# A change to a kernel

A Trainium2 kernel in raw Bass. Each change is traced through the code before it is run; then its result is given, and at the end why.

## The inputs

From the reference program:

~~~python
D_MODEL = 1024
BATCH = 1
SEQ = 512
DEPTH = 2
DEC_BATCH = 8
DEC_SEQ = 4
PAST_LEN = 2048
PAGE_SIZE = 128
N_META = 16
BLOCK = 128
META_PAD = BLOCK - N_META
CHUNK_A = 128
CHUNK_C = 64
H_A = 4
DK_A = 128
DV_A = 128
H_B = 8
DH_B = 64
H_C = 4
DK_C = 128
DV_C = 256
GATE_RANK = 16
GATE_TAU = 16.0
SB_BIAS_INIT = -6.5
D_FF = 4 * D_MODEL
N_EVEN = (DEPTH + 1) // 2
N_ODD = DEPTH // 2
MIX_EVEN = H_A * DV_A + H_B * DH_B
MIX_ODD = H_C * DV_C
EVEN_SPLITS = (H_A * DK_A, H_A * DK_A, H_A * DV_A, H_A * DV_A, H_A, H_A, H_B * DH_B, H_B * DH_B, H_B * DH_B)
ODD_SPLITS = (H_C * DK_C, H_C * DK_C, H_C * DV_C, H_C * DV_C, GATE_RANK)
EVEN_IN = sum(EVEN_SPLITS)
ODD_IN = sum(ODD_SPLITS)
EPS = 1e-6
kernel_name = "hybrid_mlstm_stickbreak_gla_decode_step"
f32 = jnp.float32
_drawn_inputs = setup_inputs
def setup_inputs(seed: int = 0) -> dict:
    key = jax.random.key(seed)
    ks = jax.random.split(key, 24)
    n_pages = PAST_LEN // PAGE_SIZE
    n_pool = (DEC_BATCH * n_pages * 5) // 4
    nrm = jax.random.normal
    page_table = jax.random.permutation(ks[8], n_pool)[:DEC_BATCH * n_pages].reshape(DEC_BATCH, n_pages).astype(jnp.int32)
    b_gate_even = jnp.concatenate([0.1 * nrm(ks[12], (N_EVEN, H_A)), 3.0 + 0.1 * nrm(ks[13], (N_EVEN, H_A))], axis=-1)
    return {
        "x_prompt": nrm(ks[0], (BATCH, SEQ, D_MODEL), f32),
        "x_sample": nrm(ks[1], (DEC_BATCH, DEC_SEQ, D_MODEL), f32),
        "cache_sb_k": nrm(ks[2], (N_EVEN, n_pool, PAGE_SIZE, H_B, DH_B), f32),
        "cache_sb_v": nrm(ks[3], (N_EVEN, n_pool, PAGE_SIZE, H_B, DH_B), f32),
        "state_mlstm_c": nrm(ks[4], (N_EVEN, DEC_BATCH, H_A, DK_A, DV_A), f32),
        "state_mlstm_n": nrm(ks[5], (N_EVEN, DEC_BATCH, H_A, DK_A), f32),
        "state_mlstm_m": nrm(ks[6], (N_EVEN, DEC_BATCH, H_A), f32),
        "state_gla_s": 0.1 * nrm(ks[7], (N_ODD, DEC_BATCH, H_C, DK_C, DV_C), f32),
        "page_table": page_table,
        "meta_tokens": nrm(ks[9], (N_META, D_MODEL), f32),
        "norm_gains": 1.0 + 0.02 * nrm(ks[10], (DEPTH, 4, D_MODEL), f32),
        "w_in_even": nrm(ks[11], (N_EVEN, D_MODEL, EVEN_IN), f32) * D_MODEL ** -0.5,
        "b_gate_even": b_gate_even,
        "b_sb_even": SB_BIAS_INIT + 0.3 * nrm(ks[23], (N_EVEN, H_B), f32),
        "g_head_even": 1.0 + 0.02 * nrm(ks[14], (N_EVEN, H_A * DV_A), f32),
        "w_out_even": nrm(ks[15], (N_EVEN, MIX_EVEN, D_MODEL), f32) * MIX_EVEN ** -0.5,
        "w_in_odd": nrm(ks[16], (N_ODD, D_MODEL, ODD_IN), f32) * D_MODEL ** -0.5,
        "w_gate_up_odd": nrm(ks[17], (N_ODD, GATE_RANK, H_C * DK_C), f32) * GATE_RANK ** -0.5,
        "b_gate_up_odd": 0.1 * nrm(ks[18], (N_ODD, H_C * DK_C), f32),
        "g_head_odd": 1.0 + 0.02 * nrm(ks[19], (N_ODD, H_C * DV_C), f32),
        "w_out_odd": nrm(ks[20], (N_ODD, MIX_ODD, D_MODEL), f32) * MIX_ODD ** -0.5,
        "w_up": nrm(ks[21], (DEPTH, D_MODEL, D_FF), f32) * D_MODEL ** -0.5,
        "w_down": nrm(ks[22], (DEPTH, D_FF, D_MODEL), f32) * D_FF ** -0.5,
    }
def setup_inputs(seed=0):
    import zlib
    import numpy as np
    out = dict(_drawn_inputs(seed))
    spreads = {}
    factors = {}
    for name, (base, spread) in spreads.items():
        noise = np.random.default_rng([zlib.crc32(name.encode()), seed]).standard_normal(out[name].shape)
        drawn = base * np.exp(spread * noise) if base else spread * noise
        out[name] = __import__('jax').numpy.asarray(drawn.astype(out[name].dtype))
    for name, factor in factors.items():
        out[name] = (out[name] * factor).astype(out[name].dtype)
    return out
~~~

## The kernel

This version passes the check below. Parts that the changes do not touch are left out, as marked.

~~~python
from contextlib import ExitStack
import numpy as np
import concourse.bass as bass
from concourse import mybir
D = 1024
P = 128
KB = D // P
SEQ, N_META, DEC_B, DEC_T = 512, 16, 8, 4
N_SAMP = DEC_B * DEC_T
N_TOK = SEQ + N_SAMP + N_META
HALF = N_TOK // 2
N_TILE = SEQ // P
SAMP0, META0 = SEQ, SEQ + N_SAMP
T4 = N_SAMP + N_META
H_A, H_B, H_C = 4, 8, 4
DH_B = 64
DV_C = 256
# ... lines 18 to 20 left out
N_EVEN_BLK = 28
QA, KA, VA, OA, QB, KBB, VB = range(0, 28, 4)
N_ODD_BLK = 24
QC, KC, VC, RC = 0, 4, 8, 16
# ... lines 25 to 70 left out
class Own:
    def __init__(self, eng, sem):
        self.eng, self.sem, self.n, self.loop, self.per = eng, sem, 0, 0, 0
    def link(self, ins):
        self.n += 1
        ins.then_inc(self.sem, 1)
        self.eng.wait_ge(self.sem, self.loop + self.n)
# ... lines 78 to 82 left out
def build(nc, x, weights, w_gate, w_gdn, w_gup, k_cache, v_cache, pages, c_in, gla_in, m_in, gains, g_even, g_odd,
# ... lines 84 to 88 left out
    with ctx:
# ... lines 90 to 94 left out
        ROW = N_TOK * 4
# ... lines 96 to 113 left out
        pj = at("pj", o_pj, [P, N_EVEN_BLK, N_TOK])
# ... lines 115 to 122 left out
        bsb = at("bsb", o_s + 352, [P, H_B])
# ... lines 124 to 133 left out
        ident = cst[:, C_ID:C_ID + P]
        ones = cst[:, C_ONE:C_ONE + P]
        after = cst[:, C_U:C_U + P]
        strict = cst[:, C_SBM:C_SBM + P]
        ps = ctx.enter_context(nc.psum_tensor("ps", [P, 8, 512], f32))
# ... lines 139 to 184 left out
        WZ = 1280
        WA = WZ + SEQ + N_META
        z = at("z", o, [P, WA]); o += 4 * WA
        lz = at("lz", o, [P, WA]); o += 4 * WA
        sp = at("sp", o, [P, WA]); o += 4 * WA
        qz = at("qz", o, [P, 2, N_TOK]); o += 2 * ROW
        assert o <= o_pj + 16 * ROW
        o = o_xn
        kP = at("kP", o, [P, N_TOK]); o += ROW
        vF = at("vF", o, [P, N_TOK]); o += ROW
        vP = at("vP", o, [P, 5, P]); o += 2560
        vnew = at("vnew", o, [N_SAMP, 4, P])
        outm = at("outm", o, [P, 4 * P]); o += 2048
# ... lines 198 to 201 left out
        bh = at("bh", o, [P, 2]); o += 32
        assert o <= o_raw
        KOFF = [0, 512, 896, 1152]
        own = None
# ... lines 206 to 211 left out
        S = {n: sem(n) for n in NAMES}
# ... lines 213 to 215 left out
        CREDIT = 16
# ... lines 217 to 234 left out
        COLS = [slice(0, HALF), slice(HALF, N_TOK)]
        def proj_pe(pe, name):
            s0, n0 = SLAB0[name], PJ0[name]
            with pe.Fori(0, NS[name] // 2) as i:
                for par in range(2):
                    pe.wait_ge(S["lo"], i * 2 + (s0 + par + 3))
                    for f in range(2):
                        for h in range(2):
                            bank = 4 * par + 2 * f + h
                            pe.wait_ge(S[("pj_act", "pj_dve")[h]], i * 4 + (2 * n0 + 2 * par + f + 1 + CREDIT - 4))
# ... lines 245 to 248 left out
        def proj_act(act, name):
            s0, n0 = SLAB0[name], PJ0[name]
            with act.Fori(0, NS[name] // 2) as i:
                for par in range(2):
                    act.wait_ge(S["pj_done"], i * 8 + (4 * (n0 + par) + CREDIT))
                    split_hi(act, i + (s0 + par + 1) // 2, 1 - par)
                    for f in range(2):
                        act.wait_ge(S["pj_done"], i * 8 + (4 * (n0 + par) + 2 * f + 1 + CREDIT))
                        act.activation(pj[:, bass.ds(i * 4 + (2 * par + f), 1), COLS[0]], ps[:, 4 * par + 2 * f, 0:HALF],
                                       ACT.Copy).then_inc(S["pj_act"], 1)
        def proj_dve(dve, name):
            s0, n0 = SLAB0[name], PJ0[name]
            with dve.Fori(0, NS[name] // 2) as i:
                for par in range(2):
                    split_lo(dve, i + (s0 + par + 1) // 2, 1 - par)
                    for f in range(2):
                        dve.wait_ge(S["pj_done"], i * 8 + (4 * (n0 + par) + 2 * f + 2 + CREDIT))
# ... lines 266 to 271 left out
        def mlp_pe(pe, L):
            s0, d0, u0 = SLAB0[f"mlp{L}"], 128 * L + CREDIT, 64 * L
            with pe.Fori(0, MLP_GROUPS) as g:
                for par in range(2):
                    pe.wait_ge(S["lo"], g * 4 + (s0 + par + 3))
                    for f in range(2):
                        for h in range(2):
                            j = 4 * par + 2 * f + h
                            pe.wait_ge(S["d_dve"], g * 16 + (d0 - 8 + j + 1))
# ... lines 281 to 284 left out
                for par in range(2):
                    pe.wait_ge(S["lo"], g * 4 + (s0 + par + 5))
                    for h in range(2):
                        if par == 0:
                            pe.wait_ge(S["u_lo"], g * 8 + (u0 + 9 + h))
                        for d in range(4):
# ... lines 291 to 293 left out
                            else:
                                pe.wait_ge(S["d_dve"], g * 16 + (d0 + j + 1))
# ... lines 296 to 299 left out
        def mlp_act(act, L):
            s0, d0, u0 = SLAB0[f"mlp{L}"], 128 * L + CREDIT, 64 * L
            def group(g, last=False):
                for par in range(2):
# ... lines 304 to 308 left out
                    for f in range(2):
                        for h in range(2):
                            j = 4 * par + 2 * f + h
                            act.wait_ge(S["up_done"], g * 8 + (u0 + j + 1))
                            act.wait_ge(S["u_lo"], g * 8 + (u0 + j + 1))
# ... lines 314 to 325 left out
        def mlp_dve(dve, L):
            s0, d0, u0 = SLAB0[f"mlp{L}"], 128 * L + CREDIT, 64 * L
            own.link(dve.memset(pj[:, 0:8, :], 0.0))
            def group(g, last=False):
                for par in range(2):
                    split_lo(dve, g * 2 + (s0 + par + 1) // 2, 1 - par)
                    for f in range(2):
                        for h in range(2):
# ... lines 334 to 336 left out
                            dve.tensor_tensor(dlo[:, 2 * par + f, COLS[h]], rsq[:, h],
                                              dhi[:, 2 * par + f, COLS[h]].bitcast(f32), ALU.subtract)\
                               .then_inc(S["u_lo"], 1)
                split_lo(dve, g * 2 + (s0 + 2) // 2, 1)
                for par in range(2):
                    if par == 1 and not last:
                        split_lo(dve, g * 2 + (s0 + 4) // 2, 0)
                    for h in range(2):
                        for d in range(4):
                            dve.wait_ge(S["dn_done"], g * 16 + (d0 + 8 * par + 4 * h + d + 1))
                            y = pj[:, 4 * par + d, COLS[h]]
                            dve.tensor_tensor(y, ps[:, 4 * h + d, 0:HALF], y, ALU.add).then_inc(S["d_dve"], 1)
# ... lines 349 to 375 left out
        def prenorm_dve(dve, n, L, g, q):
            for h in range(2):
                dve.wait_ge(S["n_rs"], 2 * n + h + 1)
                for k in range(KB):
                    ins = dve.scalar_tensor_tensor(xn[:, k, COLS[h]], hT[:, k, COLS[h]], gn[:, L, g, k:k + 1],
                                                   rstd[:, h], ALU.mult, ALU.mult)
                ins.then_inc(S["n_xn"], 1)
# ... lines 383 to 388 left out
        def postnorm_dve(dve, n, L, g):
            for h in range(2):
                dve.wait_ge(S["n_rs"], 2 * n + h + 1)
                for k in range(KB):
                    ins = dve.scalar_tensor_tensor(xn[:, k, COLS[h]], pj[:, k, COLS[h]], gn[:, L, g, k:k + 1],
# ... lines 394 to 396 left out
        def split_mix_act(act, q, parts):
            for src, dst in parts:
                act.activation(xhi[:, dst:dst + 4, :], pj[:, src:src + 4, :], ACT.Copy).then_inc(S["n_hi"], 1)
# ... lines 400 to 433 left out
        def rows_dve(dve):
# ... lines 435 to 462 left out
            own.link(dve.tensor_copy(chunk(R_WK, 0, SEQ), chunk(R_RM, 0, SEQ)[:, :, P - 1:P].to_broadcast([H_A, 4, P])))
            own.link(dve.tensor_copy(samp(R_WK), samp(R_RM)[:, :, DEC_T - 1:DEC_T].to_broadcast([H_A, DEC_B, DEC_T])))
            own.link(dve.tensor_copy(rows[:, R_WK, META0:N_TOK], rows[:, R_RM, N_TOK - 1:N_TOK].to_broadcast([H_A, N_META])))
# ... lines 466 to 474 left out
            own.link(dve.tensor_copy(mst[:, :], rows[:, R_M, SAMP0 + DEC_T - 1:META0:DEC_T]))
            dve.sem_inc(S["gts_ok"], 1)
        def rows_pe(pe):
            pe.wait_ge(S["r_e"], 3)
            for c in range(5):
                n = P if c < 4 else T4
                for q, r in enumerate((R_W, R_A, R_WK, R_T)):
                    mm = pe.transpose(ps[0:n, 0, 16 * c + 4 * q:16 * c + 4 * q + 4], rows[:, r, P * c:P * c + n],
                                      ident[0:H_A, 0:H_A])
# ... lines 484 to 486 left out
        def mlstm_dve(dve):
            dve.wait_ge(S["c0ld"], 16)
            with dve.Fori(0, H_A) as i:
                own.start(i, 26)
                dve.tensor_copy(qkv[:, 0, :], pj[:, bass.ds(i + QA, 1), :].rearrange("p a n -> p (a n)"))
                dve.tensor_scalar(qkv[:, 1, :], pj[:, bass.ds(i + KA, 1), :].rearrange("p a n -> p (a n)"),
                                  float(P) ** -0.5, None, ALU.mult)
                dve.tensor_copy(qkv[:, 2, :], pj[:, bass.ds(i + VA, 1), :].rearrange("p a n -> p (a n)"))
                dve.tensor_copy(selh[:, :], cst[0:H_A, bass.ds(i * P + C_SEL, P)])
                dve.tensor_copy(ghc[:, :], gev[:, bass.ds(i, 1)])
                own.link(dve.tensor_copy(gh[:, :, :], gts[:, :, :].rearrange("p c (q h) -> p c q h", h=4)
                                         [:, :, :, bass.ds(i, 1)].rearrange("p c q h -> p c (q h)")))
                dve.tensor_copy(qm[:, :].rearrange("p (s c) -> p s c", c=36)[:, :, 0:4],
                                qkv[:, 0, SAMP0:META0].rearrange("p (s t) -> p s t", t=DEC_T)).then_inc(S["m_cp"], 1)
# ... lines 501 to 514 left out
                dve.tensor_tensor(sT[:, 0:SEQ], ps[:, 5, :], dec[:, 0:SEQ], ALU.mult)
                dve.tensor_tensor(sT[0:T4, SEQ:N_TOK], ps[0:T4, 6, 0:T4], dec[0:T4, SEQ:N_TOK], ALU.mult)\
# ... lines 517 to 522 left out
                dve.tensor_copy(cfin[:, bass.ds(i, 1), :], Cs[:, 4:5, :]).then_inc(S["m_C"], 1)
# ... lines 524 to 530 left out
                for s in range(DEC_B):
                    kv = ps[:, 2 + s // 3, (s % 3) * P1:(s % 3 + 1) * P1]
                    st = c0[:, bass.ds(i, 1), s, :].rearrange("p a n -> p (a n)")
# ... lines 534 to 549 left out
                dve.scalar_tensor_tensor(pj[:, bass.ds(i, 1), 0:SEQ].rearrange("p a n -> p (a n)"), ps[:, 7, :],
                                         ghc[:, 0:1], so[:, 0:SEQ],
                                         ALU.mult, ALU.mult)
                own.link(dve.scalar_tensor_tensor(pj[:, bass.ds(i, 1), SEQ:N_TOK].rearrange("p a n -> p (a n)"), ps[:, 2, 0:T4],
                                                  ghc[:, 0:1], so[:, SEQ:N_TOK], ALU.mult, ALU.mult))
                own.end(H_A)
        def mlstm_act(act):
            with act.Fori(0, H_A) as i:
                act.wait_ge(S["m_cp"], i + 1)
                act.activation(so[:, :], pj[:, bass.ds(i + OA, 1), :].rearrange("p a n -> p (a n)"), ACT.Exp, scale=-1.0).then_inc(S["m_a"], 1)
# ... lines 560 to 566 left out
                act.activation(dec[0:T4, SEQ:N_TOK], ps[0:T4, 4, 0:T4], ACT.Exp, bias=gh[0:T4, 4, A_:A_ + 1])\
                   .then_inc(S["m_D"], 1)
                act.wait_ge(S["m_hn"], i + 1)
                for c in range(5):
                    ins = act.activation(sT[:, 0:P], hn[:, c, :], ACT.Square, accum_out=ssq[:, c:c + 1])
                    ins.then_inc(S["m_sq"], 1)
# ... lines 573 to 576 left out
        def mlstm_pe(pe):
            with pe.Fori(0, H_A) as i:
# ... lines 579 to 581 left out
                for c in range(4):
                    pe.transpose(ps[:, 0, c * P:(c + 1) * P], tile(k, c), ident)
                    pe.transpose(ps[:, 1, c * P:(c + 1) * P], tile(v, c), ident)
                pe.transpose(ps[0:T4, 2, 0:P], tile(k, 4), ident)
                pe.transpose(ps[0:T4, 2, P:2 * P], tile(v, 4), ident).then_inc(S["m_tr"], 1)
                pe.matmul(ps[:, 3, :], selh[:, :], rows[:, R_RM, 0:SEQ], start=True, stop=False)
                for c in range(4):
                    pe.matmul(ps[:, 3, c * P:(c + 1) * P], ident, cst[:, C_NEG:C_NEG + P], start=False, stop=c == 3)
                pe.matmul(ps[0:T4, 4, 0:T4], selh[:, 0:T4], rows[:, R_RM, SEQ:N_TOK], start=True, stop=False)
                pe.matmul(ps[0:T4, 4, 0:T4], ident[0:T4, 0:T4], cst[0:T4, C_NEG4:C_NEG4 + T4], start=False, stop=True)
                pe.matmul(ps[:, 4, 64:68], selh[:, :], rows[:, R_W, P - 1:SEQ:P], start=True, stop=True)
                pe.matmul(ps[:, 4, 68:76], selh[:, :], rows[:, R_W, SAMP0 + DEC_T - 1:META0:DEC_T], start=True, stop=True)\
# ... lines 594 to 597 left out
                for s in range(DEC_B):
                    mm = pe.matmul(ps[0:N_SAMP, 7, 0:P1], qm[:, N_SAMP * s:N_SAMP * (s + 1)],
                                   c0[:, bass.ds(i, 1), s, :].rearrange("p a n -> p (a n)"), start=s == 0, stop=s == DEC_B - 1)
# ... lines 601 to 608 left out
                pe.matmul(ps[0:T4, 5, 0:P1], sT[0:T4, SEQ:N_TOK], vx[0:T4, 4, :], start=True, stop=True)
# ... lines 610 to 622 left out
                for c in range(4):
                    pe.transpose(ps[:, 7, c * P:(c + 1) * P], hn[:, c, :], ident)
                pe.transpose(ps[:, 2, 0:T4], hn[0:T4, 4, :], ident[0:T4, 0:T4]).then_inc(S["m_yt"], 1)
        def new_pe(pe):
            pe.wait_ge(S["d_q"], 1)
            for p in range(4):
                pe.matmul(ps[0:N_SAMP, 5, 64 * p:64 * p + 64], pj[:, KBB + p, SAMP0:META0],
                          qbd[:, p, :, :].rearrange("p s c -> p (s c)"), start=True, stop=True)
                mm = pe.transpose(ps[0:N_SAMP, 6, P * p:P * p + P], pj[:, VB + p, SAMP0:META0], ident)
# ... lines 632 to 638 left out
        def softplus_act(act, src, dst, s, k0):
            act.activation(dst, src, ACT.Abs).then_inc(s, 1)
            act.wait_ge(s, k0 + 1)
            act.activation(dst, dst, ACT.Exp, scale=-1.0).then_inc(s, 1)
            act.wait_ge(s, k0 + 2)
            n = dst.shape[0]
            return act.activation(dst, dst, ACT.Ln, bias=one[0:n, 0:1])
        def new_act(act):
            act.wait_ge(S["d_zs"], 1)
            softplus_act(act, zn[:, :], ln_[:, :], S["a_x"], 0).then_inc(S["d_l"], 1)
            act.wait_ge(S["d_t"], 1)
            act.activation(zn[:, :], zn[:, :], ACT.Exp).then_inc(S["d_e"], 1)
        def new_dve(dve):
            own.link(dve.memset(qbd[:, :, :, :], 0.0))
            for r, c in ((0, 0), (64, 4)):
                ins = dve.tensor_copy(qbd[r:r + 64, :, :, c:c + 4],
                                      pj[r:r + 64, QB:QB + 4, SAMP0:META0].rearrange("p b (s t) -> p b s t", t=DEC_T))
                if r == 0:
                    own.link(ins)
            ins.then_inc(S["d_q"], 1)
# ... lines 659 to 662 left out
            v4 = lambda a: a.rearrange("p (s h t) -> p s h t", h=2, t=DEC_T)
            for p in range(4):
                ins = dve.scalar_tensor_tensor(v3(col(zn, p)), v3(ps[0:N_SAMP, 5, 64 * p:64 * p + 64]), DH_B ** -0.5,
                                               bsr[0:N_SAMP, 8 * p:8 * p + 8].rearrange("p (o c) -> p o c", o=1)
                                               .to_broadcast([N_SAMP, DEC_B, 8]), ALU.mult, ALU.add)
            ins.then_inc(S["d_zs"], 1)
# ... lines 669 to 671 left out
            msk = cst[0:N_SAMP, C_NEWM:C_NEWM + N_SAMP].rearrange("p (s o t) -> p s o t", o=1, t=DEC_T)\
                .to_broadcast([N_SAMP, DEC_B, 2, DEC_T])
            for p in range(4):
                ins = dve.tensor_tensor(v4(col(spn, p)), v4(col(spn, p)), msk, ALU.mult)
            ins.then_inc(S["d_sp"], 1)
# ... lines 677 to 679 left out
            for p in range(4):
                ins = dve.tensor_tensor(v4(col(zn, p)), v4(col(zn, p)), msk, ALU.mult)
            ins.then_inc(S["d_w"], 1)
# ... lines 683 to 687 left out
        def load_group(sp_, cache, buf, ready, used, i, u, g):
# ... lines 689 to 691 left out
            for a in range(PG):
                at_ = u * N_PAGES + N_PAGES - 1 - (4 * a + g)
                page = sp_.value_load(ptab[0:1, bass.ds(i * (2 * N_PAGES) + at_, 1)], min_val=0, max_val=N_POOL - 1)
                if a == 0 and buf is kbuf:
                    sp_.wait_ge(S[used], i * 8 + (4 * u + g + 1))
                sp_.dma_start(buf[g][:, a].rearrange("p b n -> p (b n)") if buf is kbuf else buf[g][:, a],
                              cache[bass.ds(page, 1), :, :].rearrange("a p n -> (a p) n")).then_inc(ready[g], 16)
        def load_k(sp_, i, u, g):
            load_group(sp_, k_cache, kbuf, KLD, "k_used", i, u, g)
        def load_v(sp_, i, u, g):
            load_group(sp_, v_cache, vbuf, VLD, "v_used", i, u, g)
        def qs_dve(dve, i, u):
            dve.tensor_copy(qs[:, :, 0:8], qbd[:, :, bass.ds(i * 2 + u, 1), :].rearrange("p b s c -> p b (s c)"))\
               .then_inc(S["b_q"], 1)
        def qk_pe(pe, i, u):
            pe.wait_ge(S["b_q"], i * 2 + (u + 1))
            for g in range(4):
# ... lines 709 to 713 left out
                mm.then_inc(S["k_used"], 1)
        def tr_pe(pe, i, u):
            pe.wait_ge(S["b_zr"], i * 2 + (u + 1))
            for a in range(PG):
                mm = pe.transpose(ps[:, 6, P * a:P * a + P], zr[:, P * a:P * a + P], ident)
# ... lines 719 to 724 left out
        def pv_pe(pe, i, u):
            pe.wait_ge(S["b_w"], i * 2 + (u + 1))
            pe.wait_ge(S["b_ev"], i * 2 + (u + 1))
            for g in range(4):
                pe.wait_ge(VLD[g], i * 128 + 64 * (u + 1))
                for a in range(PG):
                    mm = pe.matmul(ps[ROWN * g:ROWN * (g + 1), 7, :], lg[:, u % 2, 4 * a + g, :], vbuf[g][:, a, :],
                                   start=a == 0, stop=a == PG - 1)
                mm.then_inc(S["v_used"], 1)
# ... lines 734 to 742 stand in the diff
               .then_inc(S["b_zr"], 1)
        def page_act(act, i, u):
            act.wait_ge(S["b_z"], i * 2 + (u + 1))
            if u:
                act.wait_ge(S["v_used"], i * 8 + 4 * u)
            softplus_act(act, ps[:, 6, :].rearrange("p (a c) -> p a c", c=ROWN), lg[:, u % 2], S["b_x"],
                         i * 4 + 2 * u).then_inc(S["b_l"], 1)
        def page_exp(act, i, u):
            act.wait_ge(S["b_t"], i * 2 + (u + 1))
            act.activation(lg[:, u % 2], lg[:, u % 2], ACT.Exp).then_inc(S["b_w"], 1)
        def page_z_dve(dve, i, u):
            dve.tensor_copy(sg[0:N_SAMP, :, 0:1].rearrange("p (b c) o -> p b (c o)", c=8),
                            spn[:, :].rearrange("p (b s c) -> p b s c", s=DEC_B, c=8)
                            [:, :, bass.ds(i * 2 + u, 1), :].rearrange("p b s c -> p b (s c)"))
# ... lines 757 to 762 left out
            dve.tensor_tensor_scan(f2(ssg), f2(smk), f2(sg), 0.0, ALU.mult, ALU.add).then_inc(S["b_sp"], 1)
        def page_sub(dve, i, u):
            dve.wait_ge(S["b_A"], i * 2 + (u + 1))
            dve.tensor_tensor(lg[:, u % 2], zg[:, :, :], ps[:, 6, :].rearrange("p (c a) -> p a c", a=N_PAGES), ALU.subtract)\
               .then_inc(S["b_t"], 1)
        def own_heads_dve(dve, i, u):
            dve.wait_ge(S["v_used"], i * 8 + (4 * u + 8))
            dve.tensor_tensor(outm[:, :].rearrange("p (h d) -> p h d", d=DH_B), ps[:, 7, :]
                              .rearrange("p (h d) -> p h d", d=DH_B),
# ... lines 772 to 778 stand in the diff
                                        osn[r:r + 64, :].rearrange("p (b s c) -> p b s c", s=DEC_B, c=8)
                                        [:, :, bass.ds(i * 2 + u, 1), c:c + 4].rearrange("p b s c -> p b (s c)"), ALU.add)
            ins.then_inc(S["b_ev"], 1)
        WID = [SEQ - P * k for k in range(4)]
# ... lines 783 to 832 stand in the diff
                dve.tensor_tensor(buf[:, KOFF[k]:KOFF[k] + P], buf[:, KOFF[k]:KOFF[k] + P], strict, ALU.mult)
            return dve.tensor_tensor(buf[0:N_META, METAQ], buf[0:N_META, METAQ], strict[0:N_META, 0:N_META], ALU.mult)
        def psp_dve(dve, i, j):
            dve.wait_ge(S["a_l"], i * 2 + (j + 1))
            for r, c in FULL:
                own.link(dve.scalar_tensor_tensor(sp[r, c], z[r, c], 0.0, lz[r, c], ALU.max, ALU.add))
                own.link(dve.scalar_tensor_tensor(z[r, c], z[r, c], 0.0, lz[r, c], ALU.min, ALU.subtract))
            diag_mask(dve, sp).then_inc(S["a_sp"], 1)
        def suffixes_pe(pe, i, j):
            pe.wait_ge(S["a_sp"], i * 2 + (j + 1))
            for k in range(4):
                b, c = ZB[k]
                pe.matmul(ps[:, b, c:c + WID[k]], after, sp[:, KOFF[k]:KOFF[k] + WID[k]], start=True, stop=k == 3)
                for l in range(k + 1, 4):
                    o_ = P * (l - k)
                    pe.matmul(ps[:, b, c + o_:c + WID[k]], ones, sp[:, KOFF[l]:KOFF[l] + WID[l]], start=False, stop=l == 3)
            pe.matmul(ps[0:N_META, 3, 0:SEQ], after[0:N_META, 0:N_META], sp[0:N_META, META], start=True, stop=False)
            for l in range(4):
                pe.matmul(ps[0:N_META, 3, P * l:SEQ], ones[:, 0:N_META], sp[:, KOFF[l]:KOFF[l] + WID[l]],
                          start=False, stop=l == 3)
            pe.matmul(ps[0:N_META, 1, 384:400], after[0:N_META, 0:N_META], sp[0:N_META, METAQ], start=True, stop=True)\
              .then_inc(S["a_A"], 1)
        def psub_dve(dve, i, j):
            dve.wait_ge(S["a_A"], i * 2 + (j + 1))
            for dst, src in (((slice(0, P), slice(0, 512)), ps[:, 0, :]), ((slice(0, P), slice(512, 896)), ps[:, 1, 0:384]),
                             ((slice(0, P), slice(896, WZ)), ps[:, 2, 0:384]), ((slice(0, N_META), META), ps[0:N_META, 3, :]),
                             ((slice(0, N_META), METAQ), ps[0:N_META, 1, 384:400])):
                ins = dve.tensor_tensor(lz[dst], z[dst], src, ALU.subtract)
            ins.then_inc(S["a_t"], 1)
        def pexp_act(act, i, j):
            act.wait_ge(S["a_t"], i * 2 + (j + 1))
            for r, c in FULL:
                ins = act.activation(lz[r, c], lz[r, c], ACT.Exp)
            ins.then_inc(S["a_e"], 1)
        def pmask_dve(dve, i, j):
            dve.wait_ge(S["a_e"], i * 2 + (j + 1))
# ... lines 869 to 886 stand in the diff
                    own.start(i, own_steps)
                for u in range(2):
                    step(i, u, False)
                if own_steps:
                    own.end(3)
            for u in range(2):
                step(3, u, u == 1)
        def load_keys(sp_):
# ... lines 895 to 898 left out
            def step(i, u, last):
                for g in range(4 if not last else 0):
                    load_k(sp_, i, u + 1, g)
            turns(sp_, step)
        def load_values(pool):
            with pool.Fori(0, DEC_B // 2) as i:
                for u in range(2):
                    for g in range(4):
# ... lines 907 to 959 stand in the diff
        cum = at("cum", o_M + 12 * ROW, [P, H_C, N_TOK])
        o = o_M + 16 * ROW
        AT = at("AT", o, [P, 5, H_C, P]); o += 5 * H_C * P * 4
        sfin = at("sfin", o, [P, H_C, DV_C])
        gmk = at("gmk", o, [P, 8, P], i32); o += 4096
        gm4 = at("gm4", o, [T4, 5, T4], i32); o += 960
        el = at("el", o, [P, H_C, 13]); o += 224
        nbg = at("nbg", o, [P, H_C]); o += 32
# ... lines 968 to 1013 left out
        def lgate_act(act):
# ... lines 1015 to 1017 left out
            for h in range(H_C):
                for k in range(2):
                    ins = act.activation(cum[:, h, COLS[k]], ps[:, 2 * h + k, 0:HALF], ACT.Identity, scale=-1.0,
                                         bias=nbg[:, h:h + 1])
            ins.then_inc(S["g_a"], 1)
            act.wait_ge(S["g_a"], 1)
            softplus_act(act, flat(cum[:, :, :]), flat(E[:, :, :]), S["g_a"], 1).then_inc(S["g_l"], 1)
            for l, w in enumerate(LEVELS[:-1]):
                act.wait_ge(S["g_ex"], l + 1)
                e = E[:, :, 0:SEQ] if w > 8 else E[:, :, :]
# ... lines 1028 to 1032 left out
            for a, b, c in ((0, 4, cum[:, :, P - 1:SEQ:P]), (4, 12, cum[:, :, SAMP0 + DEC_T - 1:META0:DEC_T]),
                            (12, 13, cum[:, :, N_TOK - 1:N_TOK])):
                act.activation(el[:, :, a:b], c, ACT.Exp, scale=-1.0 / TAU).then_inc(S["g_el"], 1)
        def level_dve(dve, l):
            w = LEVELS[l]
            if w > 8:
                v = lambda a: a[:, :, 0:SEQ].rearrange("p h (b c) -> p h b c", c=2 * w)
                lo, hi, ref = (slice(0, w), slice(w, 2 * w), slice(w - 1, w))
                sl = lambda a, r: v(a)[:, :, :, r]
                shape = [P, H_C, SEQ // (2 * w), w]
# ... lines 1043 to 1048 left out
            q, k = pj[:, QC:QC + 4, :], pj[:, KC:KC + 4, :]
# ... lines 1050 to 1073 left out
        def levels_pe(pe):
            for u, (l, c) in enumerate(UNITS):
# ... lines 1076 to 1083 left out
                for h in range(H_C):
                    k, q = (X[l % 2][:, h, cols],) * 2 if l < 7 else (pj[:, KC + h, cols], pj[:, QC + h, cols])
                    mm = pe.matmul(ps[0:n, u % 8, h * n:h * n + n], k, q, start=True, stop=True)
                mm.then_inc(S["g_p"], 1)
        def gla_pre_dve(dve):
# ... lines 1089 to 1091 left out
            dve.tensor_scalar(pj[:, QC:QC + 4, :], pj[:, QC:QC + 4, :], float(P) ** -0.5, None, ALU.mult)
# ... lines 1093 to 1104 left out
            own.link(dve.tensor_tensor(X[0][:, :, :], pj[:, QC:QC + 4, :], E[:, :, :], ALU.mult))
            ch = lambda a: a[:, :, 0:SEQ].rearrange("p h (c t) -> p h c t", t=P)
            sm = lambda a: a[:, :, SAMP0:META0].rearrange("p h (s t) -> p h s t", t=DEC_T)
            dve.tensor_tensor(ch(E), ch(cum), ch(cum)[:, :, :, P - 1:P].to_broadcast([P, H_C, 4, P]), ALU.subtract)
            dve.tensor_tensor(sm(E), sm(cum), sm(cum)[:, :, :, DEC_T - 1:DEC_T].to_broadcast([P, H_C, DEC_B, DEC_T]), ALU.subtract)
            dve.tensor_tensor(E[:, :, META0:N_TOK], cum[:, :, META0:N_TOK],
                              cum[:, :, N_TOK - 1:N_TOK].to_broadcast([P, H_C, N_META]), ALU.subtract).then_inc(S["g_ex"], 1)
            dve.wait_ge(S["g_E"], 9)
            own.link(dve.tensor_tensor(X[1][:, :, :], pj[:, KC:KC + 4, :], E[:, :, :], ALU.mult))
# ... lines 1114 to 1117 left out
        def gla_dve(dve):
            with dve.Fori(0, H_C // 2) as i:
                own.start(i, 20)
                for j in range(2):
# ... lines 1122 to 1124 left out
                    dve.tensor_scalar(gq[:, :], one_(X[0][:, bass.ds(hd, 1), :]), 1.0, None, ALU.mult)
                    dve.tensor_copy(gk[:, :], one_(X[1][:, bass.ds(hd, 1), :]))
                    dve.tensor_copy(ATh[:, :, :], AT[:, :, bass.ds(hd, 1), :].rearrange("p c h n -> p c (h n)"))
                    dve.tensor_copy(gv[:, :, :], pj[:, bass.ds(i * 4 + (VC + 2 * j), 2), :])
                    dve.tensor_copy(elh[:, :], one_(el[:, bass.ds(hd, 1), :]))
                    own.link(dve.tensor_copy(gos[:, :], god[:, bass.ds(i * 4 + 2 * j, 2)]))
                    dve.tensor_copy(gqm[:, :].rearrange("p (s c) -> p s c", c=52)[:, :, 0:4],
                                    gq[:, SAMP0:META0].rearrange("p (s t) -> p s t", t=DEC_T)).then_inc(S["h_cp"], 1)
# ... lines 1133 to 1147 left out
                    dve.tensor_copy(sfin[:, bass.ds(hd, 1), :], Ss[:, 4:5, :]).then_inc(S["h_S"], 1)
                    dve.wait_ge(S["h_t4"], n)
                    for s in range(DEC_B):
                        b, o_ = SKV[s]
                        ins = dve.scalar_tensor_tensor(s0b[:, j, s, :], s0b[:, j, s, :], elh[:, 4 + s:5 + s],
                                                       ps[:, b, o_:o_ + DV_C], ALU.mult, ALU.add)
                    ins.then_inc(S["h_s0"], 1)
                    dve.wait_ge(S["h_rs"], n)
                    for c in range(4):
                        ins = dve.tensor_scalar(on[:, c, :], ps[:, 4 + c // 2, (c % 2) * DV_C:(c % 2 + 1) * DV_C],
# ... lines 1158 to 1161 left out
                    own.link(dve.tensor_tensor(sr[:, :, :], sr[:, :, :], pj[:, bass.ds(i * 4 + (RC + 2 * j), 2), :], ALU.mult))
                    dve.wait_ge(S["h_yt"], n)
                    for b in range(2):
                        blk = one_(pj[:, bass.ds(i * 4 + (VC + 2 * j + b), 1), :])
                        own.link(dve.scalar_tensor_tensor(blk[:, 0:SEQ], ps[:, 6 + b, :], gos[:, b:b + 1], sr[:, b, 0:SEQ],
                                                 ALU.mult, ALU.mult))
                        ins = dve.scalar_tensor_tensor(blk[:, SEQ:N_TOK], ps[:, 0, T4 * b:T4 * b + T4], gos[:, b:b + 1],
                                                       sr[:, b, SEQ:N_TOK], ALU.mult, ALU.mult)
                    ins.then_inc(S["h_mix"], 1)
# ... lines 1171 to 1173 left out
        def gla_act(act):
            with act.Fori(0, H_C // 2) as i:
                for j in range(2):
                    n = i * 2 + (j + 1)
                    act.wait_ge(S["h_cp"], n)
                    rr = pj[:, bass.ds(i * 4 + (RC + 2 * j), 2), :]
# ... lines 1180 to 1193 left out
        def gla_pe(pe):
            with pe.Fori(0, H_C // 2) as i:
                for j in range(2):
# ... lines 1197 to 1200 left out
                    for c in range(4):
                        pe.transpose(ps[:, 0, c * P:(c + 1) * P], tile(gk, c), ident)
                        for b in range(2):
                            pe.transpose(ps[:, 2 + c // 2, (c % 2) * DV_C + b * P:(c % 2) * DV_C + (b + 1) * P],
                                         tile(gv[:, b], c), ident)
                    pe.transpose(ps[0:T4, 1, 0:P], tile(gk, 4), ident)
                    for b in range(2):
                        mm = pe.transpose(ps[0:T4, 1, P + b * P:2 * P + b * P], tile(gv[:, b], 4), ident)
# ... lines 1209 to 1230 left out
                    for b in range(2):
                        for c in range(4):
                            pe.transpose(ps[:, 6 + b, c * P:(c + 1) * P], on[:, c, b * P:(b + 1) * P], ident)
                    for b in range(2):
                        mm = pe.transpose(ps[:, 0, T4 * b:T4 * b + T4], on[0:T4, 4, b * P:(b + 1) * P], ident[0:T4, 0:T4])
# ... lines 1236 to 1240 left out
        def _(sp_):
            for half in range(2):
                sp_.dma_start(hT[:, 4 * half:4 * half + 4, :], x[:, 4 * half:4 * half + 4, :]).then_inc(S["xld"], 16)
            for dst, src in ((cst[:, :], const), (gn[:, :, :, :], gains), (gev[:, :], g_even), (god[:, :], g_odd),
                             (bgu[:, :], b_gup), (bsb[:, :], b_sb), (bsr[:, :], b_sbrow), (bcol[:, :], b_sbcol), (bg[:, :], b_gate),
# ... lines 1246 to 1249 left out
            sp_.wait_ge(S["pj_done"], 4 * S_EVEN + CREDIT)
            load_keys(sp_)
            sp_.wait_ge(S["b_ev"], 9)
# ... lines 1253 to 1255 left out
        def _(pool):
            pool.wait_ge(S["pj_done"], 4 * S_EVEN + CREDIT)
            pool.dma_start(rows[:, R_RST, :], reset[0:H_A, :]).then_inc(S["rst"], 16)
            pool.dma_start(c0[:, :, :, :], c_in).then_inc(S["c0ld"], 16)
            pool.wait_ge(S["pj_act"], 2 * S_EVEN + CREDIT)
            pool.wait_ge(S["pj_dve"], 2 * S_EVEN + CREDIT)
            for b in range(2):
                pool.dma_start(kv_out[:, 4 * b:4 * b + 4, :], pj[:, KBB + 4 * b:KBB + 4 * b + 4, :]).then_inc(S["out"], 16)
            pool.wait_ge(S["gts_ok"], 1)
            pool.dma_start(m_prompt, rows[:, R_M, SEQ - 1:SEQ]).then_inc(S["mout"], 16)
# ... lines 1266 to 1276 left out
            pool.wait_ge(S["pj_done"], 4 * (PJ0["odd"] + S_ODD) + CREDIT)
# ... lines 1278 to 1284 left out
                pool.dma_start(s_sample[h], s0b[:, h % 2, :, :]).then_inc(S["sst"], 16)
                pool.wait_ge(S["sst"], 16 * h + 16)
                if h + 2 < H_C:
                    pool.dma_start(s0b[:, h % 2, :, :], gla_in[h + 2]).then_inc(SLD[h % 2], 16)
            pool.dma_start(s_prompt.rearrange("h p n -> p h n"), sfin[:, :, :]).then_inc(S["sst"], 16)
            pool.wait_ge(S["sst"], 16 * (H_C + 1))
            pool.sem_inc(S["sfree"], 1)
            pool.wait_ge(S["n_h"], 8)
            pool.dma_start(y_out, hT[:, :, :]).then_inc(S["out"], 16)
# ... lines 1294 to 1300 stand in the diff
            gates_pe(pe)
            pe.wait_ge(S["n_lo"], 2)
            proj_pe(pe, "even")
            rows_pe(pe)
            mlstm_pe(pe)
            new_pe(pe)
            attn_pe(pe)
            pe.wait_ge(S["n_lo"], 4)
# ... lines 1309 to 1329 left out
        def _(act):
            act.preload_act_table_set("natural_log_exp_and_others")
            act.wait_ge(S["xld"], 32)
            act.wait_ge(S["cld"], 16 * N_CONST)
            act.wait_ge(S["rows1"], 1)
            split_hi(act, 0, 0)
            norm_act(act, 0, hT, split=0)
            gates_act(act)
            proj_act(act, "even")
            rows_act(act)
# ... lines 1340 to 1346 stand in the diff
            pj_all(act, "out0")
            norm_act(act, 1, pj[:, 0:8, :])
            act.wait_ge(S["n_h"], 2)
            norm_act(act, 2, hT, split=1)
            mlp_act(act, 0)
            act.wait_ge(S["d_dve"], 128 + CREDIT)
            norm_act(act, 3, pj[:, 0:8, :])
            act.wait_ge(S["n_h"], 4)
# ... lines 1355 to 1364 left out
            norm_act(act, 5, pj[:, 0:8, :])
# ... lines 1366 to 1368 left out
            act.wait_ge(S["d_dve"], 256 + CREDIT)
            norm_act(act, 7, pj[:, 0:8, :])
        @block.vector
        def _(dve):
# ... lines 1373 to 1387 left out
            split_mix_dve(dve, 1, ((0, 0), (QB, 4)))
# ... lines 1389 to 1408 left out
def lay_out(i):
# ... lines 1410 to 1426 left out
    return {
# ... lines 1428 to 1444 left out
        "b_sbrow": np_(np.broadcast_to(np.repeat(i["b_sb_even"][0], DEC_T), (P, 32))),
        "b_sbcol": np_(np.tile(np.repeat(i["b_sb_even"][0], DEC_T), 4)[:, None]),
# ... lines 1447 to 1451 left out
def kernel(**inputs):
# ... lines 1453 to 1468 left out
    prompt = lambda a: np.concatenate([a[META0:], a[:SEQ]]).reshape(1, 1, N_META + SEQ, H_B, DH_B)
    samp = lambda a: a[SAMP0:META0].reshape(1, DEC_B, DEC_T, H_B, DH_B)
    cp, cs = cp.transpose(1, 0, 2), cs.transpose(2, 1, 0, 3)
    out = (y[:SEQ].reshape(1, SEQ, D), y[SAMP0:META0].reshape(DEC_B, DEC_T, D), prompt(k), prompt(v),
# ... lines 1473 to 1475 left out
~~~

## The check

Each version is built for the chip and then run in the instruction-level simulator with its race detector on. The run must end, and the outputs must be finite and agree with the reference within bounds. A version can fail by a data race, a semaphore race, a deadlock, NaN or inf, wrong values, a read of memory that it has not written, or a refusal by the build. The simulator fills memory that was never written with NaN and refuses most reads of bytes that still belong to an earlier tile.

## Change 1, to the kernel above

~~~diff
--- before.py
+++ after.py
@@ -734,9 +734,10 @@
         def out_pe(pe, i, u):
             pe.wait_ge(S["b_om"], i * 2 + (u + 1))
             for p in range(4):
-                mm = pe.matmul(ps[:, 7, DEC_T * p:DEC_T * (p + 1)], outm[:, P * p:P * p + P],
+                pe.matmul(ps[:, 7, DEC_T * p:DEC_T * (p + 1)], outm[:, P * p:P * p + P],
                                cst[:, C_QRY:C_QRY + DEC_T], start=True, stop=True)
-            mm.then_inc(S["b_o"], 1)
+            pe.matmul(ps[:, 7, 64:64 + N_META], vP[0:N_META, 4, :], lz[0:N_META, METAQ], start=True, stop=True)\
+              .then_inc(S["b_o"], 1)
         def page_z_act(act, i, u):
             act.wait_ge(S["k_used"], i * 8 + (4 * u + 8))
             act.activation(zr[:, :], ps[:, 5, :], ACT.Identity, bias=bcol[:, 0:1], scale=DH_B ** -0.5)\
@@ -772,7 +773,6 @@
                               cst[:, C_HEAD:C_HEAD + H_B].rearrange("p (h o) -> p h o", o=1)
                               .to_broadcast([P, H_B, DH_B]), ALU.mult).then_inc(S["b_om"], 1)
         def page_out(dve, i, u):
-            dve.wait_ge(S["b_o"], i * 2 + (u + 1))
             for r, c in ((0, 0), (64, 4)):
                 ins = dve.tensor_tensor(pj[r:r + 64, QB:QB + 4, bass.ds(i * (2 * DEC_T) + (SAMP0 + DEC_T * u), DEC_T)],
                                         ps[r:r + 64, 7, 0:16].rearrange("p (b c) -> p b c", c=DEC_T),
@@ -783,50 +783,55 @@
         ZB = [(0, 0), (1, 0), (2, 0), (2, 256)]
         META = slice(WZ, WZ + SEQ)
         METAQ = slice(WZ + SEQ, WA)
-        def pair_dve(dve, i):
-            blk = lambda b: pj[:, bass.ds(i + b, 1), :].rearrange("p a n -> p (a n)")
-            dve.memset(qz[:, :, :], 0.0)
-            dve.tensor_copy(bh[:, :], bsb[:, bass.ds(i * 2, 2)])
-            own.link(dve.tensor_copy(kP[:, :], blk(KBB)))
+        def pair_dve(dve, i, u):
+            blk = lambda b: pj[:, bass.ds(i + (b + u // 2), 1), :].rearrange("p a n -> p (a n)")
+            dve.tensor_copy(bh[:, :], bsb[:, bass.ds(i * 2 + u, 2)])
+            dve.tensor_copy(kP[:, :], blk(KBB))
             dve.tensor_copy(vF[:, :], blk(VB))
             for j in range(2):
                 r = 64 * j
-                ins = dve.tensor_copy(qz[r:r + 64, j, :], pj[r:r + 64, bass.ds(i + QB, 1), :].rearrange("p a n -> p (a n)"))
-                if j == 0:
-                    own.link(ins)
+                ins = dve.tensor_copy(qz[r:r + 64, j, :],
+                                      pj[r:r + 64, bass.ds(i + (QB + u // 2), 1), :].rearrange("p a n -> p (a n)"))
             ins.then_inc(S["a_in"], 1)
-            dve.wait_ge(S["v_tr"], i + 1)
+        def values_pe(pe, i, u):
+            if u:
+                pe.wait_ge(S["a_o"], i * 2 + (u + 1))
+            for c in range(4):
+                pe.transpose(ps[:, 4, P * c:P * c + P], vF[:, P * c:P * c + P], ident)
+            pe.transpose(ps[0:N_META, 7, 384:512], vF[:, META0:N_TOK], ident).then_inc(S["v_tr"], 1)
+        def values_dve(dve, i, u):
+            dve.wait_ge(S["v_tr"], i + (u // 2 + 1))
             dve.tensor_copy(vP[:, 0:4, :], ps[:, 4, :].rearrange("p (c n) -> p c n", n=P))
-            dve.tensor_copy(vP[0:N_META, 4, :], ps[0:N_META, 2, 384:512]).then_inc(S["v_ev"], 1)
-        def pz_pe(pe, i, j):
+            dve.tensor_copy(vP[0:N_META, 4, :], ps[0:N_META, 7, 384:512]).then_inc(S["v_ev"], 1)
+        def pz_pe(pe, i, u):
+            j = u % 2
             if j == 0:
-                pe.wait_ge(S["a_in"], i + 1)
-                for c in range(4):
-                    pe.transpose(ps[:, 4, P * c:P * c + P], vF[:, P * c:P * c + P], ident)
-                pe.transpose(ps[0:N_META, 2, 384:512], vF[:, META0:N_TOK], ident).then_inc(S["v_tr"], 1)
-                pe.wait_ge(S["v_ev"], i + 1)
-            else:
-                pe.wait_ge(S["a_o"], i * 2 + 1)
+                pe.wait_ge(S["a_in"], i + (u // 2 + 1))
+            if u:
+                pe.wait_ge(S["a_t"], i * 2 + u)
             for k in range(4):
                 b, c = ZB[k]
                 pe.matmul(ps[:, b, c:c + WID[k]], kP[:, P * k:P * k + P], qz[:, j, P * k:SEQ], start=True, stop=True)
             pe.matmul(ps[0:N_META, 3, 0:SEQ], kP[:, META0:N_TOK], qz[:, j, 0:SEQ], start=True, stop=True)
             pe.matmul(ps[0:N_META, 1, 384:400], kP[:, META0:N_TOK], qz[:, j, META0:N_TOK], start=True, stop=True)\
               .then_inc(S["a_z"], 1)
-        def pz_act(act, i, j):
-            act.wait_ge(S["a_z"], i * 2 + (j + 1))
-            if j == 1:
-                act.wait_ge(S["a_w"], i * 2 + 1)
+        def pz_act(act, i, u):
+            j = u % 2
+            act.wait_ge(S["a_z"], i * 2 + (u + 1))
             c = DH_B ** -0.5
             for dst, src in ((z[:, 0:512], ps[:, 0, :]), (z[:, 512:896], ps[:, 1, 0:384]), (z[:, 896:WZ], ps[:, 2, 0:384])):
                 ins = act.activation(dst, src, ACT.Identity, scale=c, bias=bh[:, j:j + 1])
             for dst, src in ((z[0:N_META, META], ps[0:N_META, 3, :]), (z[0:N_META, METAQ], ps[0:N_META, 1, 384:400])):
                 ins = act.activation(dst, src, ACT.Identity, scale=c, bias=bh[0:N_META, j:j + 1])
             ins.then_inc(S["a_x2"], 1)
-        def psoft_act(act, i, j):
-            act.wait_ge(S["a_x2"], i * 10 + (5 * j + 1))
-            softplus_act(act, z[:, 0:WZ], lz[:, 0:WZ], S["a_x2"], i * 10 + (5 * j + 1))
-            softplus_act(act, z[0:N_META, WZ:WA], lz[0:N_META, WZ:WA], S["a_x2"], i * 10 + (5 * j + 3)).then_inc(S["a_l"], 1)
+        def psoft_act(act, i, u):
+            if u:
+                act.wait_ge(S["a_v"], i * 2 + u)
+            act.wait_ge(S["a_x2"], i * 10 + (5 * u + 1))
+            softplus_act(act, z[:, 0:WZ], lz[:, 0:WZ], S["a_x2"], i * 10 + (5 * u + 1))
+            if u:
+                act.wait_ge(S["b_o"], i * 2 + u)
+            softplus_act(act, z[0:N_META, WZ:WA], lz[0:N_META, WZ:WA], S["a_x2"], i * 10 + (5 * u + 3)).then_inc(S["a_l"], 1)
         FULL = [(slice(0, P), slice(0, WZ)), (slice(0, N_META), slice(WZ, WA))]
         def diag_mask(dve, buf):
             for k in range(4):
@@ -869,18 +874,19 @@
             diag_mask(dve, lz).then_inc(S["a_w"], 1)
         def pv_prompt_pe(pe, i, j):
             pe.wait_ge(S["a_w"], i * 2 + (j + 1))
-            if j == 1:
-                pe.wait_ge(S["a_o"], i * 2 + 1)
+            pe.wait_ge(S["a_o"], i * 2 + (j + 1))
+            if j == 0:
+                pe.wait_ge(S["v_ev"], i + 1)
             pe.matmul(ps[:, 4, :], vP[0:N_META, 4, :], lz[0:N_META, META], start=True, stop=False)
             for k in range(4):
-                pe.matmul(ps[:, 4, P * k:SEQ], vP[:, k, :], lz[:, KOFF[k]:KOFF[k] + WID[k]], start=False, stop=k == 3)
-            pe.matmul(ps[:, 2, 384:400], vP[0:N_META, 4, :], lz[0:N_META, METAQ], start=True, stop=True).then_inc(S["a_v"], 1)
+                mm = pe.matmul(ps[:, 4, P * k:SEQ], vP[:, k, :], lz[:, KOFF[k]:KOFF[k] + WID[k]], start=False, stop=k == 3)
+            mm.then_inc(S["a_v"], 1)
         def pout_dve(dve, i, j):
-            dve.wait_ge(S["a_v"], i * 2 + (j + 1))
+            dve.wait_ge(S["b_o"], i * 2 + (j + 1))
             r = slice(64 * j, 64 * j + 64)
             blk = pj[r, bass.ds(i + QB, 1), :].rearrange("p a n -> p (a n)")
             dve.tensor_scalar(blk[:, 0:SEQ], ps[r, 4, :], 1.0, None, ALU.mult)
-            dve.tensor_scalar(blk[:, META0:N_TOK], ps[r, 2, 384:400], 1.0, None, ALU.mult).then_inc(S["a_o"], 1)
+            dve.tensor_scalar(blk[:, META0:N_TOK], ps[r, 7, 64:64 + N_META], 1.0, None, ALU.mult).then_inc(S["a_o"], 1)
         def turns(eng, step, own_steps=None):
             with eng.Fori(0, 3) as i:
                 if own_steps:
@@ -907,53 +913,67 @@
                         load_v(pool, i, u, g)
         def attn_pe(pe):
             def step(i, u, last):
-                pz_pe(pe, i, u)
                 suffix_pe(pe, i, u)
+                suffixes_pe(pe, i, u)
                 if not last:
                     qk_pe(pe, i, u + 1)
-                suffixes_pe(pe, i, u)
+                pv_pe(pe, i, u)
                 if not last:
+                    pz_pe(pe, i, u + 1)
                     tr_pe(pe, i, u + 1)
-                pv_pe(pe, i, u)
                 pv_prompt_pe(pe, i, u)
                 out_pe(pe, i, u)
+                if u == 1 and not last:
+                    values_pe(pe, i, u + 1)
             qk_pe(pe, 0, 0)
+            pz_pe(pe, 0, 0)
             tr_pe(pe, 0, 0)
+            values_pe(pe, 0, 0)
             turns(pe, step)
         def attn_act(act):
             def step(i, u, last):
-                pz_act(act, i, u)
                 page_exp(act, i, u)
-                psoft_act(act, i, u)
                 if not last:
                     page_z_act(act, i, u + 1)
+                pexp_act(act, i, u)
+                if not last:
+                    pz_act(act, i, u + 1)
                     page_act(act, i, u + 1)
-                pexp_act(act, i, u)
+                    psoft_act(act, i, u + 1)
             page_z_act(act, 0, 0)
+            pz_act(act, 0, 0)
             page_act(act, 0, 0)
+            psoft_act(act, 0, 0)
             turns(act, step)
         def attn_dve(dve):
             def step(i, u, last):
-                if u == 0:
-                    pair_dve(dve, i)
                 if not last:
                     qs_dve(dve, i, u + 1)
                 page_sub(dve, i, u)
-                psp_dve(dve, i, u)
+                if u == 1 and not last:
+                    pair_dve(dve, i, u + 1)
+                psub_dve(dve, i, u)
+                own_heads_dve(dve, i, u)
+                pmask_dve(dve, i, u)
                 if not last:
                     page_z_dve(dve, i, u + 1)
-                psub_dve(dve, i, u)
-                pmask_dve(dve, i, u)
-                own_heads_dve(dve, i, u)
                 pout_dve(dve, i, u)
                 page_out(dve, i, u)
+                if u == 1 and not last:
+                    values_dve(dve, i, u + 1)
+                if not last:
+                    psp_dve(dve, i, u + 1)
+            dve.memset(qz[:, :, :], 0.0)
             own.link(dve.memset(qs[:, :, :], 0.0))
             qs_dve(dve, 0, 0)
+            pair_dve(dve, 0, 0)
             dve.memset(sg[:, :, 0:1], 0.0)
             own.link(dve.memset(smk[:, :, :], 1.0))
             own.link(dve.memset(smk[:, :, 0:1], 0.0))
             page_z_dve(dve, 0, 0)
-            turns(dve, step, 12)
+            values_dve(dve, 0, 0)
+            psp_dve(dve, 0, 0)
+            turns(dve, step, 10)
         LEVELS = [64, 32, 16, 8, 4, 2, 1, 0]
         X = [at("X0", o_M, [P, H_C, N_TOK]), at("X1", o_M + 4 * ROW, [P, H_C, N_TOK])]
         E = at("E", o_M + 8 * ROW, [P, H_C, N_TOK])
@@ -1294,7 +1314,8 @@
         @block.tensor
         def _(pe):
             for name, n in (("lo", 2), ("pj_done", CREDIT), ("pj_act", CREDIT), ("pj_dve", CREDIT), ("dn_done", CREDIT),
-                            ("d_dve", CREDIT), ("u_lo", 2), ("k_used", 4), ("v_used", 4), ("b_ev", 1)):
+                            ("d_dve", CREDIT), ("u_lo", 2), ("k_used", 4), ("v_used", 4), ("b_ev", 1),
+                            ("a_o", 1)):
                 pe.sem_inc(S[name], n)
             pe.wait_ge(S["cld"], 16 * N_CONST)
             norm_pe(pe, 0)
@@ -1340,7 +1361,7 @@
             mlstm_act(act)
             new_act(act)
             attn_act(act)
-            act.wait_ge(S["a_o"], 8)
+            act.wait_ge(S["a_o"], 9)
             act.wait_ge(S["b_ev"], 9)
             split_mix_act(act, 1, ((0, 0), (QB, 4)))
             proj_act(act, "out0")
~~~

### Trace

1. Hunks in order.
- `out_pe`: gains a matmul into `ps[:, 7, 64:80]` from `vP[0:16, 4]` and `lz[0:16, METAQ]`; it now carries `b_o`.
- `page_out`: loses its `b_o` wait.
- `pair_dve`: takes `u`; drops the `qz` memset, two `own.link`, the `v_tr` wait. New `values_pe` (bank 4, bank 7 cols 384:512, `v_tr`) and `values_dve` (`vP`, `v_ev`). `pz_pe` waits `a_in`, `a_t`. `pz_act` loses `a_w`. `psoft_act` gains `a_v`, `b_o`.
- `pv_prompt_pe`: waits `a_o`, `v_ev`; bank 2 matmul gone. `pout_dve`: waits `b_o`, reads bank 7.
- `attn_pe`, `attn_act`, `attn_dve`: prologues added, steps reordered; `turns(dve, step, 10)`.
- `a_o` precredited 1; final ACT wait 9.

2. Notation. Step t = 2i+u, t = 0..7; `turns` runs t = 0..5 in the loop, then 6 and 7 (last). Calls with `u + 1` address t+1. Precredits: `a_o` 1, `b_ev` 1, `k_used` 4, `v_used` 4.

3. `own` count. `psp_dve` links 4 times and runs in both steps of a trip: 8. The old 12 was 8 plus 2 in `pair_dve` plus 2 more, one per step, in unprinted lines (757 to 762 are the candidate). New: 8 + 0 + 2 = 10, matching `turns(dve, step, 10)`.

4. `a_o`. `pout_dve`(t) brings it to t+2. `pv_prompt_pe`(t) waits `i * 2 + (j + 1)` = t+1: pout(t-1) done, t=0 met by the credit. `values_pe(i, 2)` waits 2i+3: for i=0 that is 3, pout(1). Final 9 = 1+8. `a_in`, `v_tr`, `v_ev`: 1 after the prologue, 2 after t=1, 4 after t=5; waits `i + (u // 2 + 1)` and `i + 1` fit.

5. Could a cycle form at t=0? PE: suffix(0), suffixes(0) needs `a_sp` 1 (prologue psp), qk(1) needs `b_q` 2 (first DVE op), pv(0) needs `b_w` 1 (page_sub, page_exp), pz(1) needs `a_t` 1 (psub(0), needs `a_A` 1, already issued), tr(1) needs `b_zr` 2 (page_z_act(1), before pexp), pv_prompt(0) needs `a_w` 1 (own_heads(0), pexp(0), pmask(0)), out(0) needs `b_om` 1. ACT: pz_act(1), page_act(1), psoft(1) needs `a_v` 1, `b_o` 1. DVE page_z(1) waits in unprinted lines; its producer page_act(1) needs only tr(1) and `v_used` 4. pout(0) needs `b_o` 1, psp(1) needs `a_l` 2. At t=1, values_pe waits pout(1), values_dve follows page_out(1) and waits `v_tr` 2. No cycle; t=7 skips all look-ahead calls on all three engines.

6. Banks 0 to 3. pz(t+1) overwrites what psub(t) reads: `pe.wait_ge(S["a_t"], i * 2 + u)` = t+1. suffixes(t+1) overwrites what pz_act(t+1) reads: `a_sp` ← psp ← `a_l` ← psoft's `a_x2` wait. Both closed.

7. `z`, `lz`. pz_act(t+1) writes `z` after `a_z`, behind the `a_t` wait, so psub(t) has read it. psoft(t+1) writes `lz[:, 0:WZ]` after `a_v` ≥ t+1; the META read is the first matmul of pv_prompt(t), and the Trainium skill, TensorE: Matmul & The Clock Gate, states that matmuls complete in program order. `lz[0:16, WZ:WA]` is written after `b_o` ≥ t+1, covering the new METAQ read. `a_x2` rises by 5 per step: 1, then 2,3, then 4,5.

8. `pair_dve(i, 2)` at t=1 rewrites `bh`, `kP`, `vF`, `qz`. It follows page_sub(1), which waits `b_A` 2 from suffix(1); pz(1) and values_pe(0) precede that on PE, so `kP`, `qz`, `vF` readers are done. `bh` is read by pz_act(1): psp(1), earlier on DVE, waited `a_l` 2, downstream of the `a_x2` wait. Indices for i=2: block 3, `bsb` 6:8, in range; pout(0), pout(1) write block QB+0, not QB+1. The `qz` memset precedes `own.link(dve.memset(qs...))`, whose wait stands before pair(0).

9. `vP`. values_dve(0) writes it in the prologue; first read is behind `v_ev` 1. The rewrite waits `v_tr` 2, whose transposes follow out(1) on PE. The new matmul has K=16, M=128, N=16 fp32 into PSUM, the same operands as the removed bank 2 one.

10. Bank 4. pv_prompt(t) waits pout(t-1); values_pe waits pout(1); pv_prompt(2) waits `v_ev` 2. Ordered.

11. Bank 7 within a step. own_heads(t) after `v_used`; out(t) after `b_om`; pout(t) waits `b_o` t+1 and page_out(t) follows on DVE behind that wait, replacing the removed one. pv(t+1) waits `b_ev` t+2 = page_out(t). The second `start=True` in out clears bits only, and each write overwrites.

12. Does values_pe's `ps[0:16, 7, 384:512]` write meet page_out? DVE order at t=1: pout(1) increments `a_o` to 3, then page_out(1) reads `ps[0:64, 7, 0:16]` and `ps[64:128, 7, 0:16]`. PE at t=1: out(1), then values_pe waits `a_o` ≥ 3 only, runs four bank 4 transposes, then writes bank 7, partitions 0:16, quadrant 0. `b_ev` from page_out(1) is not waited on. So the PE write and the DVE read of bank 7, quadrant 0, are released by the same event and unordered. The Trainium skill, PSUM — Partial Sum Buffer, states that two engines on one bank and quadrant collide even at disjoint columns. Old code put this write in bank 2. The conflict recurs at t=3 and t=5.

13. Does pv(2) meet values_dve? pv(2) writes `ps[32g:32g+32, 7, :]`, g=0 covering partitions 0:16, cols 384:512. Its waits: `b_ev` 3 (page_out(1), before values_dve) and `b_w` 3 ← page_exp(2) ← `b_t` 3 ← page_sub(2), which sits on DVE after values_dve. The Trainium skill, PSUM — Partial Sum Buffer, gives the VectorE queue as strict FIFO, and psp(2) has four `own.link` waits between them. Closed; t=0 likewise through psp(0) and page_sub(0).

14. Prologue values_pe(0) has no wait. `vF` is covered by pz(0)'s `a_in` 1. On printed lines, banks 4 and 7 were last used by mLSTM, whose DVE reads of bank 7 end in an `own.link` before pair(0). What new_pe does in lines 632 to 638 is left out.

15. Weighing. Counts agree, no cycle, no unwritten read, no illegal operand. One unordered pair stands on printed lines: the bank 7 transpose in `values_pe(pe, 0, 2)` against page_out(1)'s read of the same bank and quadrant, with no semaphore on any schedule, first at t=1. The bytes are disjoint, so the values may stay right, and a check by address alone would let it through. The forecast is a PSUM bank conflict reported as a data race.

Verdict before the run: it fails with a data race (chance of passing: 22 in 100).

### Result

The version failed with a data race.

~~~text
PsumBankConflict: PSUM bank conflict (core 0): PE WRITE(ps) and the earlier DVE READ(ps) both use PSUM bank 7, partitions 0-31, and nothing orders them: the earlier instruction is DVE instruction #375 and engine PE is only synchronized with DVE instructions through #374.
Prior Instruction I-6836 : DVE TensorTensor out=[dt.float32@pj_58_set:R[DVE_tmp_6843][[15680, 64], [560, 4], [1, 4]]] in=[dt.float32@ps_set+3584:[[4096, 64], [1, 16]], dt.float32@osn_115_set:R[DVE_tmp_6837][[256, 64], [64, 4], [1, 4]]] op=AluOpType.add 
Current Instruction I-2788 :  PE Matmult out=[dt.float32@ps_set+3968:[[4096, 16], [1, 128]]] in=[dt.float32@cst_62_set:[[1252, 128], [1, 128]], dt.float32@vF_122_set+544:[[560, 128], [1, 16]]] start_tensor_calc=True stop_tensor_calc=True is_transpose=True tile_size=(128, 32) tile_position=(0, 0)  update:S[v_tr]++1
~~~

## Trying a fix

Step 12 found it. DVE #375 is `page_out(1)` reading `ps[0:64, 7, 0:16]`; I-2788 is the `vF` transpose in `values_pe`, and `a_o` covers only through #374, `pout_dve`. The repair must make that transpose wait for `b_ev` at `i * 2 + (u + 1)`, the count after `page_out`.

~~~diff
--- before.py
+++ after.py
@@ -797,4 +797,5 @@
             if u:
                 pe.wait_ge(S["a_o"], i * 2 + (u + 1))
+                pe.wait_ge(S["b_ev"], i * 2 + (u + 1))
             for c in range(4):
                 pe.transpose(ps[:, 4, P * c:P * c + P], vF[:, P * c:P * c + P], ident)
~~~

With its initial credit of 1, `b_ev` reaches 3, 5 and 7 after `page_out` at t=1, 3 and 5, exactly the new thresholds. `page_out` precedes `values_dve` on DVE and needs only the already issued `out_pe`, so no cycle forms. `pv_pe` already waits for the same counts. Space and `own` counts stay unchanged. The remaining risk is a second fault in a later trip or in left-out lines; the traced orders make a pass likely. Chance of passing: 86 in 100.

The patched version passed the check.

The run confirms the added `b_ev` wait and its counts; the patched version was not run on a chip. The patch cures the fault, but also holds the four bank 4 transposes behind `page_out`, an overlap given up. The kept `a_o` wait is now implied. "needs only the already issued `out_pe`" is false: on DVE, `page_out` also queues behind `page_z_dve`, part of which stands in left-out lines (757 to 762). No other printed place needs mending.

## Why change 1 failed

The rule comes from the Trainium skill, PSUM — Partial Sum Buffer: two engines must not access one bank and 32-partition quadrant unordered, even at disjoint columns. Before the change this transpose wrote bank 2, and the next PE write to bank 7 after `page_out`, in `pv_pe`, waited on `b_ev`. A chip is exposed too: where the two overlap in time, `PSUM_COLLISION` is raised and colliding reads mostly return wrong data.

The trace in hindsight. Step 12 decided it, with the right pair, count, bank and quadrant; its recurrence at t=3 and t=5 follows from the code but was not seen in a run.

Step 15 gives a reason that does not hold on a chip in "The bytes are disjoint, so the values may stay right": disjoint columns give no protection, and where the two accesses overlap in time, colliding reads mostly return wrong data.

The message agrees with the forecast of step 15: the checker goes by bank and quadrant, not by address alone.

Steps 3, 5, 8 and 14 rested on left-out lines (two `own` links, the producers of `b_z` and `b_A`, the rest of `new_pe`). The patched version keeps those lines and passes, which closes them for the simulator only.

To carry over. When a PE write moves to another PSUM bank, list every other engine's access to that bank and quadrant, whatever the columns. Check that, for each such engine, the count waited on is reached only at or after the last of its accesses, not at an instruction before it.
